# A change to a kernel

A Trainium2 kernel in Tile. Each change is traced through the code before it is run; then its result is given, and at the end why.

## The inputs

From the reference program:

~~~python
D_MODEL = 2048
BATCH = 1
SEQ = 256
DEPTH = 4
N_MIXERS = 3
EPS = 1e-6
BLOCK = 128
NEG_INF = -1e30
N_BUCKETS = 32
MAX_DISTANCE = 128
N_BIAS_HEADS = 32
MEM_LEN = 256
MEM_HEADS = 4
MEM_HEAD_DIM = 256
MEM_WIDTH = MEM_HEADS * MEM_HEAD_DIM
SELF_WIDTH = D_MODEL
BRANCH_WIDTH = SELF_WIDTH + MEM_WIDTH
A_HEADS = 16
A_Q_LORA = 1536
A_KV_LORA = 512
A_NOPE = 128
A_ROPE = 64
A_V = 128
ROPE_THETA = 10000.0
A_IN = A_Q_LORA + A_KV_LORA + A_ROPE + MEM_WIDTH + BRANCH_WIDTH
B_HEADS = N_BIAS_HEADS
B_KV_HEADS = 4
B_HEAD_DIM = 64
IDX_HEADS = 16
IDX_DIM = 64
IDX_TOPK_MAX = 256
B_IN = (B_HEADS * B_HEAD_DIM + 2 * B_KV_HEADS * B_HEAD_DIM + IDX_HEADS * IDX_DIM
        + IDX_DIM + IDX_HEADS + MEM_WIDTH + BRANCH_WIDTH)
C_HEADS = N_BIAS_HEADS
C_KV_HEADS = 4
C_HEAD_DIM = 64
WINDOW = 128
C_IN = C_HEADS * C_HEAD_DIM + 2 * C_KV_HEADS * C_HEAD_DIM + MEM_WIDTH + BRANCH_WIDTH
N_A = (DEPTH + 2) // 3
N_B = (DEPTH + 1) // 3
N_C = DEPTH // 3
_drawn_inputs = setup_inputs
def setup_inputs(seed: int = 0) -> dict:
    key = jax.random.key(seed)
    ks = jax.random.split(key, 16)
    nrm = jax.random.normal
    f32 = jnp.float32
    return {
        "x": nrm(ks[0], (BATCH, SEQ, D_MODEL), f32),
        "mem": nrm(ks[1], (BATCH, MEM_LEN, D_MODEL), f32),
        "norm_in": 1.0 + 0.02 * nrm(ks[2], (DEPTH, D_MODEL), f32),
        "final_norm": 1.0 + 0.02 * nrm(ks[3], (D_MODEL,), f32),
        "mem_norm": 1.0 + 0.02 * nrm(ks[4], (D_MODEL,), f32),
        "rel_bias": 0.2 * nrm(ks[5], (N_BUCKETS, N_BIAS_HEADS), f32),
        "w_in_a": nrm(ks[6], (N_A, D_MODEL, A_IN), f32) * D_MODEL ** -0.5,
        "a_q_norm": 1.0 + 0.02 * nrm(ks[7], (N_A, A_Q_LORA), f32),
        "w_uq": nrm(ks[8], (N_A, A_Q_LORA, A_HEADS * (A_NOPE + A_ROPE)), f32) * A_Q_LORA ** -0.5,
        "a_kv_norm": 1.0 + 0.02 * nrm(ks[9], (N_A, A_KV_LORA), f32),
        "w_ukv": nrm(ks[10], (N_A, A_KV_LORA, A_HEADS * (A_NOPE + A_V)), f32) * A_KV_LORA ** -0.5,
        "w_in_b": nrm(ks[11], (N_B, D_MODEL, B_IN), f32) * D_MODEL ** -0.5,
        "w_in_c": nrm(ks[12], (N_C, D_MODEL, C_IN), f32) * D_MODEL ** -0.5,
        "c_sinks": nrm(ks[13], (N_C, C_HEADS), f32),
        "w_mem_kv": nrm(ks[14], (DEPTH, D_MODEL, 2 * MEM_WIDTH), f32) * D_MODEL ** -0.5,
        "w_out": nrm(ks[15], (DEPTH, BRANCH_WIDTH, D_MODEL), f32) * BRANCH_WIDTH ** -0.5,
    }
def setup_inputs(seed=0):
    import zlib
    import numpy as np
    out = dict(_drawn_inputs(seed))
    spreads = {}
    factors = {'norm_in': 3.601,
     'final_norm': 2.943,
     'mem_norm': 8.0,
     'a_q_norm': 8.0,
     'a_kv_norm': 8.0,
     'c_sinks': 5.247}
    for name, (base, spread) in spreads.items():
        noise = np.random.default_rng([zlib.crc32(name.encode()), seed]).standard_normal(out[name].shape)
        drawn = base * np.exp(spread * noise) if base else spread * noise
        out[name] = __import__('jax').numpy.asarray(drawn.astype(out[name].dtype))
    for name, factor in factors.items():
        out[name] = (out[name] * factor).astype(out[name].dtype)
    return out
~~~

## The kernel

This version passes the check below. Parts that the changes do not touch are left out, as marked.

~~~python
import math
from contextlib import ExitStack
import concourse.bass as bass
import concourse.tile as tile
from concourse import mybir
from concourse._compat import with_exitstack
F32 = mybir.dt.float32
F32R = mybir.dt.float32r
I32 = mybir.dt.int32
AF = mybir.ActivationFunctionType
OP = mybir.AluOpType
AX = mybir.AxisListType
P = 128
HALF = 64
S = 256
D = 2048
EPS = 1e-6
NEG = -1e30
TAKEN = -3e38
BIG = 3e38
A_QL, A_KVL, A_ROPE, A_NOPE = 1536, 512, 64, 128
MEMW = 1024
ST = 2
N_TAB = 384
PQ, AUX, WR, PT, WARM = 5, 4, 5, 4, 9
@with_exitstack
def kernel_body(ctx: ExitStack, tc: tile.TileContext, a: dict, out: bass.AP,
                             kinds=(0, 1, 2, 0)):
    nc = tc.nc
    depth = len(kinds)
    cst = ctx.enter_context(tc.tile_pool(name="cst", bufs=1))
    wp = ctx.enter_context(tc.tile_pool(name="wp", bufs=1))
    act = ctx.enter_context(tc.tile_pool(name="act", bufs=1))
    wk = ctx.enter_context(tc.tile_pool(name="wk", bufs=1))
    ps = ctx.enter_context(tc.tile_pool(name="ps", bufs=1, space=bass.MemoryType.PSUM))
    dr = ctx.enter_context(tc.tile_pool(name="dr", bufs=1, space=bass.MemoryType.DRAM))
    def misc(name, dt=F32):
        return ps.tile([P, 512], dt, name=name, tag="mp", bufs=4)
    def tmp(name, n=512, dt=F32):
        return wk.tile([P, n], dt, name=name, tag=f"t{n}", bufs=3)
    def small(name, n, dt=F32, bufs=None):
        return wk.tile([P, n], dt, name=name, tag=f"s{n}" if bufs is None else name,
                       bufs=bufs or 6)
    def f32(ap):
        return ap.bitcast(F32)
    def part_tile(dt=F32R):
        return wk.tile([P, 512], dt, name="hl", tag="hl", bufs=2)
    def copy_act(o, i, scale=1.0):
        inst = nc.scalar.activation(o, i, AF.Copy, scale=scale)
        if pinned:
            tc.keep_in_program_order(inst)
    pinned = []
    def split(hi, lo, src):
        copy_act(hi, src)
        nc.vector.tensor_sub(lo, src, f32(hi))
    x = [cst.tile([P, D], F32, name=f"x{t}") for t in range(2)]
    xin = a["x"].rearrange("b (t p) d -> t p (b d)", p=P)
    min_ = a["mem"].rearrange("b (t p) d -> t p (b d)", p=P)
    gvec = cst.tile([P, P], F32, name="gvec")
    tc.keep_in_program_order(nc.scalar.dma_start(gvec, a["l_norms"]))
    class Features:
        def __init__(self, src, c):
            self.q = act.tile([P, 4, S], F32, name="ft", tag="pq", bufs=PQ)
            self.src = src[:, 4 * c:4 * c + 4, :]
        def load(self, h):
            tc.keep_in_program_order(
                nc.sync.dma_start(self.q[:, 2 * h:2 * h + 2, :], self.src[:, 2 * h:2 * h + 2, :]))
    mft = [Features(a["l_mem"], c) for c in range(4)]
    mft[0].load(0)
    ident = cst.tile([P, P], F32, name="ident")
    warm = small("warm", 2)
    nc.vector.memset(warm, 0.0)
    tc.keep_in_program_order(nc.scalar.activation(warm, warm, AF.Exp))
    identr = cst.tile([P, P], F32R, name="identr")
    ones = cst.tile([P, P], F32, name="ones")
    nc.vector.memset(ones, 1.0)
    wu = misc("wu")
    for _ in range(WARM):
        nc.tensor.matmul(wu[:, :P], ones, ones, start=True, stop=True)
    caus = cst.tile([P, S], F32, name="caus")
    cos = cst.tile([P, 2, A_ROPE], F32, name="cos")
    sin = cst.tile([P, 2, A_ROPE], F32, name="sin")
    nsink = cst.tile([P, 16], F32, name="nsink")
    def first_rows(c):
        for t in range(2):
            cs = slice(c * 512, (c + 1) * 512)
            tc.keep_in_program_order(nc.sync.dma_start(x[t][:, cs], xin[t][:, cs]))
    def late_constants():
        tc.keep_in_program_order(nc.gpsimd.dma_start(caus, a["c_caus"]))
        tc.keep_in_program_order(nc.gpsimd.dma_start(cos, a["c_cos"].rearrange("(t p) d -> p t d", p=P)))
        tc.keep_in_program_order(nc.gpsimd.dma_start(sin, a["c_sin"].rearrange("(t p) d -> p t d", p=P)))
        tc.keep_in_program_order(nc.gpsimd.dma_start(nsink, a["l_sinks"]))
        nc.vector.tensor_scalar(nsink, nsink, -1.0, None, op0=OP.mult)
    flat = [dr.tile([32, N_TAB], F32, name=f"flat{v}") for v in range(2)]
    tabs = [[dr.tile([HALF, 8, N_TAB], F32, name=f"tab{v}{g}") for g in range(4)] for v in range(2)]
    def bias_table(v):
        oh = wk.tile([32, N_TAB], F32, name="oh", tag="t512", bufs=3)
        tc.keep_in_program_order(nc.gpsimd.dma_start(oh, a["c_onehot"]))
        rb = wk.tile([32, 32], F32, name="rb", tag="rb", bufs=1)
        tc.keep_in_program_order(nc.gpsimd.dma_start(rb, a["rel_bias"]))
        mk = wk.tile([32, N_TAB], F32, name=f"mk{v}", tag="t512", bufs=3)
        tc.keep_in_program_order(nc.gpsimd.dma_start(mk, a["c_tabmask"][v]))
        pt = misc("pt")
        nc.tensor.matmul(pt[:32, :N_TAB], rb, oh, start=True, stop=True)
        tb = act.tile([P, 2, 4, S], F32, name=f"tb{v}", tag="y", bufs=2)[:32, 0, :2, :].rearrange(
# ... lines 106 to 108 left out
    def table_copies(v, g):
        src = bass.AP(tensor=flat[v].tensor, offset=flat[v].offset + g * 8 * N_TAB,
                      ap=[[0, HALF], [1, 8 * N_TAB]])
        tc.keep_in_program_order(nc.gpsimd.dma_start(tabs[v][g].rearrange("p h n -> p (h n)"), src))
    def not_before(col):
        tc.keep_in_program_order(nc.gpsimd.tensor_copy(small("tick", 1), col))
    def rsqrt_mean(dst, ssq, n):
        m = ssq.shape[-1]
        v = small("rv", m)
        nc.vector.tensor_scalar(v, ssq, 1.0 / n, EPS, op0=OP.mult, op1=OP.add)
        i0 = small("ri", m, I32)
        nc.vector.tensor_scalar(i0, v.bitcast(I32), 1, None, op0=OP.arith_shift_right)
        i1 = small("rj", m, I32)
        nc.vector.tensor_scalar(i1, i0, -1.0, float(0x5F3759DF), op0=OP.mult, op1=OP.add)
        y = i1.bitcast(F32)
        for it in range(3):
            u = small("ru", m)
            nc.vector.scalar_tensor_tensor(u, y, -0.5, y, op0=OP.mult, op1=OP.mult)
            w = small("rw", m)
            nc.vector.tensor_mul(w, u, v)
            y2 = dst if it == 2 else small("ry", m)
            nc.vector.scalar_tensor_tensor(y2, w, 1.5, y, op0=OP.add, op1=OP.mult)
            y = y2
    def spread(dst, cols):
        pr = misc("spr")
        for t in range(2):
            dg = wk.tile([P, S], F32, name="dg", tag="z", bufs=3)[:, :P]
            nc.vector.tensor_scalar(dg, ident, cols[:, t:t + 1], None, op0=OP.mult)
            nc.tensor.matmul(pr[:, t * P:(t + 1) * P], ones, dg, start=True, stop=True)
        nc.vector.tensor_copy(dst, pr[:, :S])
    def to_features(dst, t, src, gcol, n=4):
        tp = misc("tp")
        for j in range(n):
            nc.tensor.transpose(tp[:, j * P:(j + 1) * P], src[:, j * P:(j + 1) * P], ident)
        xg = tmp("xg")
        nc.vector.tensor_mul(xg[:, :n * P].rearrange("p (j c) -> p j c", j=n),
                             tp[:, :n * P].rearrange("p (j c) -> p j c", j=n),
                             gvec[:, gcol:gcol + n][:, :, None].to_broadcast([P, n, P]))
        sl = slice(t * P, (t + 1) * P)
        g3 = xg[:, :n * P].rearrange("p (j c) -> p j c", j=n)
        split(dst[:, 0, :n, sl], dst[:, 1, :n, sl], g3)
    def weighted_parts(dst, src, k, gcol):
        g = gvec[:, gcol + k:gcol + k + 1]
        copy_act(dst[:, 0, k, :], src[:, k, :], scale=g)
        nc.vector.scalar_tensor_tensor(dst[:, 1, k, :], src[:, k, :], g, f32(dst)[:, 0, k, :],
                                       op0=OP.mult, op1=OP.subtract)
    def square_sum(col, src):
        junk = tmp("junk")
        return nc.scalar.activation(junk[:, :src.shape[-1]], src, AF.Square, accum_out=col)
    def stage(w, k0, m, cols, each=None):
        n = cols[1] if len(cols) == 2 else cols[1] * cols[4]
        wr = wp.tile([P, ST * 512], F32, name="wr", tag="wr", bufs=WR)
        src = w[k0 * P:(k0 + m) * P, :].rearrange("(k p) n -> p k n", p=P)
        dst = wr[:, :m * n].rearrange("p (k n) -> p k n", k=m)
        if each is not None:
            for k in range(m):
                tc.keep_in_program_order(nc.sync.dma_start(dst[:, k, :], src[:, k, cols[0]:cols[0] + n]))
                each(k0 + k)
        elif len(cols) == 2:
            nc.sync.dma_start(dst, src[:, :, cols[0]:cols[0] + n])
        else:
            c0, r, step, off, width = cols
            for k in range(m):
# ... lines 172 to 176 left out
    def other_work():
        for _ in range(2):
            if steps and next(steps[0], None) is None:
                steps.pop(0)
    def parts_of(wr, c0, n):
        wh = wp.tile([P, 512], F32R, name="wh", tag="wh", bufs=3)
        wl = wp.tile([P, 512], F32R, name="wl", tag="wl", bufs=3)
        with tc.high_priority(offset=1000):
            split(wh[:, :n], wl[:, :n], wr[:, c0:c0 + n])
        return wh, wl
    def rows_by(xt, kts, w, k0, cols, name, prepare=None, each=None):
        acc = [ps.tile([P, 512], F32, name=f"acc_{name}{t}", tag="acc", bufs=4) for t in range(2)]
        for s in range(0, kts, ST):
# ... lines 190 to 192 left out
            for k in range(m):
                if prepare is not None:
                    prepare(s + k)
                wh, wl = parts_of(wr, k * n, n)
                q = xt[(s + k) // 4]
                for t in range(2):
                    xh, xl = (q[:, v, (s + k) % 4, t * P:(t + 1) * P] for v in range(2))
                    first, last = s + k == 0, s + k == kts - 1
                    nc.tensor.matmul(acc[t][:, :n], xh, wh[:, :n], start=first, stop=False)
                    nc.tensor.matmul(acc[t][:, :n], xh, wl[:, :n], start=False, stop=False)
                    nc.tensor.matmul(acc[t][:, :n], xl, wh[:, :n], start=False, stop=last)
        return acc
    def columns_by(xt, kts, w, k0, cols, name):
        acc = [ps.tile([P, 2, S], F32, name=f"acc_{name}{j}", tag="acc", bufs=4) for j in range(2)]
# ... lines 207 to 224 left out
    def columns_of(xt, kts, w, c0, tiles, name):
        acc = [ps.tile([P, 512], F32, name=f"acc_{name}{j}", tag="acc", bufs=4) for j in range(len(tiles))]
# ... lines 227 to 244 left out
    def total(acc, name="z"):
        z = wk.tile([P, S], F32, name=name, tag="z", bufs=3)
        copy_act(z, acc[:, 1, :])
        nc.vector.tensor_add(z, z, acc[:, 0, :])
        return z
    def head_parts(dst, acc):
        for j in range(2):
            copy_act(dst[:, 0, j, :], acc[j][:, 0, :])
            z = wk.tile([P, S], F32, name="zl", tag="z", bufs=3)
            nc.vector.tensor_sub(z, acc[j][:, 0, :], f32(dst)[:, 0, j, :])
            nc.vector.tensor_add(dst[:, 1, j, :], z, acc[j][:, 1, :])
    class Norm:
        def __init__(self, layer):
            self.layer = layer
            self.ss = small("xss", 8, bufs=2)
            self.at = []
        def chunk(self, c):
            q = act.tile([P, 2, 4, S], F32R, name="xT", tag="xT", bufs=4)
            self.at.append(q)
            for t in range(2):
                src = x[t][:, c * 512:(c + 1) * 512]
                to_features(q, t, src, 64 + self.layer * 16 + c * 4)
                square_sum(self.ss[:, t * 4 + c:t * 4 + c + 1], src)
        def first_chunk(self, c):
# ... lines 269 to 274 left out
            q = act.tile([P, 2, 4, S], F32R, name="xT", tag="xT", bufs=4)
# ... lines 276 to 289 left out
        def finish(self):
            s2 = small("xs2", 2)
            nc.vector.tensor_reduce(s2, self.ss.rearrange("p (t c) -> p t c", t=2), AX.X, OP.add)
            self.rstd = small("xr", 2, bufs=3)
            rsqrt_mean(self.rstd, s2, D)
            self.eighth = small("x8", 2, bufs=3)
            nc.vector.tensor_scalar(self.eighth, self.rstd, 0.125, None, op0=OP.mult)
            half = small("xh", 2)
            nc.vector.tensor_scalar(half, self.rstd, 0.5, None, op0=OP.mult)
            self.half = wk.tile([P, S], F32, name="half", tag="half", bufs=1)
            spread(self.half, half)
        def col(self, which, t):
            return getattr(self, which)[:, t:t + 1]
    mkT = [[dr.tile([P, 2, 2, S], F32R, name=f"mkT{i}{h}") for h in range(4)] for i in range(depth)]
    mv = [[dr.tile([P, 2, 2, 512], F32R, name=f"mv{i}{p}") for p in range(2)] for i in range(depth)]
    def memory():
        mrstd = cst.tile([P, 2], F32, name="mrstd")
        m16 = cst.tile([P, 2], F32, name="m16")
        mbc = act.tile([P, S], F32, name="mbc", tag="kr", bufs=1)
        mT = [act.tile([P, 2, 4, S], F32R, name="mT", tag=f"big{c}") for c in range(4)]
        mss = small("mss", 8, bufs=2)
        def each(k):
            if k % 2 and k < 15:
                mft[(k + 1) // 4].load((k + 1) // 2 % 2)
            if k == 15:
                tc.keep_in_program_order(nc.sync.dma_start(ident, a["c_ident"]))
                nc.vector.tensor_copy(identr, ident)
        def prepare(k):
            c = k // 4
            weighted_parts(mT[c], mft[c].q, k % 4, c * 4)
        def memory_rows(c):
            q = act.tile([P, 2, 512], F32, name="mrow", tag="pq", bufs=PQ)
            for t in range(2):
                tc.keep_in_program_order(
                    nc.sync.dma_start(q[:, t, :], min_[t][:, c * 512:(c + 1) * 512]))
            return q
        def row_scales(mrow):
            for c in range(4):
                for t in range(2):
                    square_sum(mss[:, t * 4 + c:t * 4 + c + 1], mrow[c][:, t, :])
            s2 = small("ms2", 2)
            nc.vector.tensor_reduce(s2, mss.rearrange("p (t c) -> p t c", t=2), AX.X, OP.add)
            rsqrt_mean(mrstd, s2, D)
            nc.vector.tensor_scalar(m16, mrstd, 0.0625, None, op0=OP.mult)
            spread(mbc, m16)
        def values(i, p_, acc):
            v = [act.tile([P, 2, 512], F32R, name="mv", tag="aux", bufs=AUX) for z in range(2)]
            for t in range(2):
                sc = mrstd[:, t:t + 1]
                copy_act(v[0][:, t, :], acc[t], scale=sc)
                nc.vector.scalar_tensor_tensor(v[1][:, t, :], acc[t], sc, f32(v[0])[:, t, :],
                                               op0=OP.mult, op1=OP.subtract)
            for z in range(2):
                nc.gpsimd.dma_start(mv[i][p_][:, z], v[z])
        def keys(i, h, acc):
            kT = act.tile([P, 2, 2, S], F32R, name="mkT", tag="pq", bufs=PQ)
            for j in range(2):
                z = total(acc[j])
                zs = wk.tile([P, S], F32, name="zs", tag="z", bufs=3)
                nc.vector.tensor_mul(zs, z, mbc)
                split(kT[:, 0, j, :], kT[:, 1, j, :], zs)
            nc.gpsimd.dma_start(mkT[i][h], kT)
# ... lines 352 to 376 left out
    def transposed(dst, srcs, c0=0):
        for i0 in range(0, len(srcs), 4):
            i1 = min(len(srcs), i0 + 4)
            tp = misc("tr", F32R)
            for i in range(i0, i1):
                nc.tensor.transpose(tp[:, (i - i0) * P:(i - i0 + 1) * P], srcs[i], identr)
            copy_act(dst(i0, i1), f32(tp)[:, :(i1 - i0) * P].rearrange("p (j c) -> p j c", c=P)[:, :, c0:])
    def four_heads(dst, rows_):
        tp = misc("tr")
        for t in range(2):
            for p in range(2):
                c = (2 * p + t) * P
                nc.tensor.transpose(tp[:, c:c + P], rows_[t][:, p * P:(p + 1) * P], ident)
        for h, main, low in ((0, slice(0, 64), slice(64, P)), (1, slice(64, P), slice(0, 64))):
            feats = tp[main].rearrange("p (j c) -> p j c", j=2)
            copy_act(dst[main, h::2, :], feats)
            nc.vector.tensor_sub(dst[low, h::2, :], feats, f32(dst)[main, h::2, :])
    def gate(nm, w, c0):
        gT = act.tile([P, 4, S], F32, name="gT", tag="gT", bufs=2)
        for h in range(2):
            acc = columns_by(nm.at, 16, w, 0, (c0 + h * S, S), "g")
            for j in range(2):
                z = total(acc[j])
                hz = wk.tile([P, S], F32, name="hz", tag="z", bufs=3)
                nc.vector.tensor_mul(hz, z, nm.half)
                th = wk.tile([P, S], F32, name="th", tag="e", bufs=4)
                nc.scalar.activation(th, hz, AF.Tanh)
                nc.vector.scalar_tensor_tensor(gT[:, 2 * h + j, :], th, 1.0, hz, op0=OP.add, op1=OP.mult)
        return gT
    def gated(y, o, gT, j):
        yt = tmp("yt")
        nc.vector.tensor_mul(yt, o, gT[:, j:j + 2, :].rearrange("p a b -> p (a b)"))
        y3 = yt.rearrange("p (a b) -> p a b", a=2)
        split(y[:, 0, j:j + 2, :], y[:, 1, j:j + 2, :], y3)
    def normalized(e, r, n):
        copy_act(e[:, :n], e[:, :n], scale=r)
    def weights_T(es, blocks):
        tp = misc("ptp")
        for i, (b, k) in enumerate(blocks):
            nc.tensor.transpose(tp[:, i * P:(i + 1) * P], es[b][:, k * P:(k + 1) * P], ident)
        return tp
    def spare(i, name, dt=F32):
        return wk.tile([P, 512], dt, name=name, tag=f"spare{i}", bufs=1)
    def attend(o, v, pT):
        for n_, (l, r_) in enumerate(((v[0], pT[0]), (v[0], pT[1]), (v[1], pT[0]))):
            nc.tensor.matmul(o, l, r_, start=n_ == 0, stop=False)
        nc.tensor.matmul(o[:, P:], v[2], pT[2], start=False, stop=True)
    def masked_softmax(score, bias, scale):
        es = []
        mn, sm = small("mn", 2), small("sm", 2)
        for b in range(2):
            n = (b + 1) * P
            sp = score(b)
            u = wk.tile([P, S], F32, name="u", tag="e", bufs=4)
# ... lines 431 to 436 left out
            e = wk.tile([P, S], F32, name="e", tag="e", bufs=4)
# ... lines 438 to 447 left out
    def memory_project(nm, i, w, mq0, g0, part, behind):
# ... lines 449 to 451 left out
        v = [act.tile([P, 2, 512], F32R, name="mvr", tag="aux", bufs=AUX) for z in range(2)]
# ... lines 453 to 455 left out
        for h in range(2):
            k = act.tile([P, 2, 2, S], F32R, name="mkr", tag="pq", bufs=PQ)
# ... lines 458 to 460 left out
            q = act.tile([P, 2, 2, S], F32R, name="mqT", tag="pq", bufs=PQ)
# ... lines 462 to 464 left out
    def memory_attend(nm, kT, v, qT, gT):
        y = act.tile([P, 2, 4, S], F32R, name="y", tag="y", bufs=2)
        for h in range(2):
            es = []
            mn, sm = small("mn", 2), small("sm", 2)
            for b in range(2):
# ... lines 471 to 479 left out
                e = wk.tile([P, S], F32, name="e", tag="e", bufs=4)
# ... lines 481 to 488 left out
            pH, pL = (wk.tile([P, 768], F32R, name="pT", tag="pT", bufs=PT)[:, :512] for z in range(2))
# ... lines 490 to 499 left out
    def rope(dst, src, t, n):
        cb = cos[:, t, None, :].to_broadcast([P, n, A_ROPE])
        q = A_ROPE // 2
        rot = wk.tile([P, 4, A_ROPE], F32, name="rot", tag="rot", bufs=1)[:, :n]
        nc.vector.tensor_mul(rot[:, :, :q], src[:, :, q:], sin[:, t, None, :q].to_broadcast([P, n, q]))
        nc.vector.tensor_mul(rot[:, :, q:], src[:, :, :q], sin[:, t, None, q:].to_broadcast([P, n, q]))
        nc.vector.tensor_mul(dst, src, cb)
        nc.vector.tensor_add(dst, dst, rot)
    class Latent:
        def __init__(self, nm, i, j):
            self.nm, self.i, self.j = nm, i, j
            self.w = a["w_in_a"][j]
            self.mq0 = A_QL + A_KVL + A_ROPE
            self.g0 = self.mq0 + MEMW
        def first(self):
            nm, w, j = self.nm, self.w, self.j
            self.cT = [act.tile([P, 2, 4, S], F32R, name=f"cT{c}", tag=f"big{c}")
                       for c in range(4)]
            acc1 = rows_by(nm.at, 16, w, 0, (A_QL, 288), "kva")
            rows_ = act.tile([P, 2, 512], F32, name="ckv", tag="aux", bufs=AUX)
# ... lines 520 to 523 left out
            self.kr = act.tile([P, 2, S], F32R, name="kr", tag="kr", bufs=1)
            for t in range(2):
                copy_act(rows_[:, t, 288:], acc2[t][:, :224], scale=nm.col("rstd", t))
                square_sum(ks[:, t:t + 1], rows_[:, t, :])
                raw = wk.tile([P, S], F32, name="krw", tag="z", bufs=3)
                copy_act(raw[:, :A_ROPE], acc2[t][:, 224:288], scale=nm.col("rstd", t))
                kr = wk.tile([P, 1, A_ROPE], F32, name="krr", tag="krr", bufs=1)
# ... lines 531 to 542 left out
            for c in range(6):
                acc = columns_by(nm.at, 16, w, 0, (c * 256, 256), "cq")
                for m in range(2):
                    n = 2 * c + m
                    z = total(acc[m])
                    s1 = sq if n == 0 else wk.tile([P, S], F32, name="cq1", tag="e", bufs=4)
# ... lines 549 to 554 left out
                    nc.vector.scalar_tensor_tensor(lo, z, gc, f32(hi), op0=OP.mult, op1=OP.subtract)
            pr = misc("cqp")
            for t in range(2):
                nc.tensor.matmul(pr[:, t:t + 1], sq[:, t * P:(t + 1) * P], ones[:, :1], start=True, stop=True)
# ... lines 559 to 567 left out
            for z, sg in zip(self.scale, (1.0, -1.0)):
                nc.vector.tensor_scalar(z, qr, sg * (A_NOPE + A_ROPE) ** -0.5, None, op0=OP.mult)
        def rotary(self, g):
            self.qr = [act.tile([P, 4, S], F32R, name="qrT", tag="aux", bufs=AUX) for z in range(2)]
            acc = rows_by(self.cT[:3], 12, a["w_uq"][self.j], 0, (g * 768, 8, 192, A_NOPE, A_ROPE), "qr")
            for z in range(2):
                rows_ = []
                for t in range(2):
                    rr = wk.tile([P, 4, A_ROPE], F32, name="qrr", tag="z", bufs=3)
                    rope(rr, acc[t][:, z * S:(z + 1) * S].rearrange("p (h d) -> p h d", h=4), t, 4)
                    rows_.append(rr.rearrange("p h d -> p (h d)"))
                four_heads(self.qr[z], rows_)
        def project(self, g):
            j = self.j
            wq, wkv = a["w_uq"][j], a["w_ukv"][j]
            qn, kn = [], []
            v = act.tile([P, 2, 512], F32R, name="va", tag="aux", bufs=AUX)
            vf = spare(g % 2, "vf")
            for half in range(2):
                acc = columns_by(self.cT[:3], 12, wq, 0, (g * 768 + half * 384, 2, 192, 0, A_NOPE), "qn")
                q = act.tile([P, 2, 2, S], F32R, name="qn", tag="pq", bufs=PQ)
                head_parts(q, acc)
                qn.append(q)
            for half in range(2):
                acc = columns_by(self.cT[3:], 4, wkv, 0, (g * 1024 + half * 512, 2, 256, 0, A_NOPE), "kn")
                k = act.tile([P, 2, 2, S], F32R, name="kn", tag="pq", bufs=PQ)
                head_parts(k, acc)
                kn.append(k)
            acc = rows_by(self.cT[3:], 4, wkv, 0, (g * 1024, 4, 256, A_NOPE, A_NOPE), "va")
            split(v[:, 0, :], v[:, 1, :], acc[0])
            copy_act(vf, acc[1])
            if g % 2 == 0:
                self.rotary(g)
            return qn, self.qr[g % 2], kn, (v[:, 0], v[:, 1], vf), gate(self.nm, self.w, self.g0 + g * 512)
        def attend(self, qn, qr, kn, v, gT):
            y = act.tile([P, 2, 4, S], F32R, name="y", tag="y", bufs=2)
            for h in range(4):
                def score(b):
                    sp = misc("sp")
                    qs = slice(b * P, (b + 1) * P)
                    q, k, z = qn[h // 2], kn[h // 2], h % 2
                    if b == 0:
                        seq = [(q[:, 0, z, qs], k[:, :, z, :P]), (q[:, 1, z, qs], k[:, :, z, :P]),
                               (qr[:, h, qs], self.kr[:, :, :P])]
                    else:
                        seq = [(q[:, 0, z, qs], k[:, 0, z, :]), (q[:, 0, z, qs], k[:, 1, z, :]),
                               (q[:, 1, z, qs], k[:, 0, z, :]),
                               (qr[:, h, qs], self.kr[:, 0, :]), (qr[:, h, qs], self.kr[:, 1, :])]
                    for n_, (l, r_) in enumerate(seq):
                        nc.tensor.matmul(sp[:, :S], l, r_, start=n_ == 0, stop=n_ == len(seq) - 1)
                    return sp
                tp = masked_softmax(score, lambda b, n: caus[:, S - n:], self.scale)
                pT = wk.tile([P, 768], F32R, name="pT", tag="pT", bufs=PT)
                pT = pT[:, :S], pT[:, S:2 * S], tmp("pf")[:, :P]
                split(pT[0], pT[1], tp[:, :S])
                copy_act(pT[2], tp[:, S:S + P])
                if h % 2 == 0:
                    o = misc("o")
                attend(o[:, (h % 2) * S:(h % 2 + 1) * S],
                       [z[:, h * P:(h + 1) * P] for z in v], pT)
                if h % 2 == 1:
                    gated(y, o, gT, h - 1)
            return y
    class Grouped:
        def __init__(self, nm, i, sparse):
            self.nm, self.i, self.sparse = nm, i, sparse
            self.w = a["w_in_b"][0] if sparse else a["w_in_c"][0]
            self.kv0 = 2048
            self.mq0 = 2560 + (1104 if sparse else 0)
            self.g0 = self.mq0 + MEMW
        def first(self):
            nm, w = self.nm, self.w
            acc = rows_by(nm.at, 16, w, 0, (self.kv0, 512), "kv")
            self.k = act.tile([P, 4, 2, S], F32R, name="kd", tag="big0")
            self.v = act.tile([P, 2, S], F32, name="vs", tag="aux", bufs=AUX)
            for t in range(2):
                sc = nm.col("rstd", t)
                self.dup(lambda i0, i1: self.k.rearrange("p g v s -> p (g v) s")
                         [:, i0:i1, t * P:(t + 1) * P], acc[t][:, :S], sc, 4)
                copy_act(self.v[:, t, :], acc[t][:, S:], scale=sc)
            if self.sparse:
                steps.append(self.select())
        def dup(self, dst, src, sc, n):
            s3 = src.rearrange("p (g d) -> p g d", g=n)
            for g0 in range(0, n, 2):
                m = min(2, n - g0)
                hl = part_tile()[:].rearrange("p (g v e d) -> p g v e d", g=2, v=2, e=2)
                for d in range(2):
                    copy_act(hl[:, :m, 0, d, :], s3[:, g0:g0 + m], scale=sc)
                    nc.vector.scalar_tensor_tensor(hl[:, :m, 1, d, :], s3[:, g0:g0 + m], sc,
                                                   f32(hl)[:, :m, 0, d, :], op0=OP.mult, op1=OP.subtract)
                transposed(lambda i0, i1: dst(2 * g0 + i0, 2 * g0 + i1),
                           [hl[:, g, v].rearrange("p a b -> p (a b)")
                            for g in range(m) for v in range(2)])
        def select(self):
            nm, w = self.nm, self.w
            iqT = [act.tile([P, 16, (64, P)[b]], F32R, name=f"iqT{b}", tag=f"big{2 - b}") for b in range(2)]
            ikd = act.tile([P, 2, S], F32R, name="ikd", tag="kr", bufs=1)
            iw = small("iw", 32, bufs=2)
            for h0 in range(0, 16, 4):
                tiles = [(0, P, 64), (P, P, 64)] + ([(S, 80, 0)] if h0 == 12 else [])
                acc = columns_of(nm.at, 16, w, 2560 + h0 * 64, tiles, "iq")
                z = tmp("zi")[:, :384].rearrange("p (j c) -> p j c", j=2)
                for j in range(2):
                    copy_act(z[:, j, :], acc[j][:, 192:384])
# ... lines 673 to 684 left out
        def indexer_keys(self, ikd, iw, acc):
            nm = self.nm
            z = wk.tile([P, S], F32, name="z", tag="z", bufs=3)
            copy_act(z[:80], acc[:80, S:])
            nc.vector.tensor_add(z[:80], z[:80], acc[:80, :S])
            tp = misc("tp")
            for t in range(2):
                nc.tensor.transpose(tp[:, t * P:t * P + 80], z[:80, t * P:(t + 1) * P], ident[:80, :80])
            for t in range(2):
                copy_act(iw[:, t * 16:(t + 1) * 16], tp[:, t * P + 64:t * P + 80], scale=nm.col("rstd", t))
                nc.vector.tensor_scalar(iw[:, t * 16:(t + 1) * 16], iw[:, t * 16:(t + 1) * 16],
                                        nm.col("rstd", t), 0.25, op0=OP.mult, op1=OP.mult)
            zs = wk.tile([P, S], F32, name="zs", tag="z", bufs=3)
            nc.vector.scalar_tensor_tensor(zs[:64], z[:64], 2.0, nm.half[:64], op0=OP.mult, op1=OP.mult)
            for rows in (slice(0, 64), slice(64, P)):
                copy_act(ikd[rows, 0, :], zs[:64])
                nc.vector.tensor_sub(ikd[rows, 1, :], zs[:64], f32(ikd)[:64, 0, :])
        def selection(self, iqT, ikd, iw, iw2):
            self.sel = act.tile([P, 3, S], F32, name="sel", tag="aux", bufs=AUX)
            for b in range(2):
                n = (b + 1) * P
                rows = slice(0, P) if b else slice(64, P)
                both = spare(0, "sco")
                sco = [both[:, z * S:(z + 1) * S] for z in range(2)]
                cur = 0
                for h in range((8, 16)[b]):
                    sp = misc("isp")
                    rl = wk.tile([P, S], F32, name="rl", tag="e", bufs=4)
                    if b == 0:
                        nc.tensor.matmul(sp[:, :S], iqT[0][:, 2 * h:2 * h + 2, :].rearrange("p h c -> p (h c)"),
                                         ikd[:, :, :P], start=True, stop=True)
                        lo = wk.tile([P, S], F32, name="isl", tag="z", bufs=3)
# ... lines 717 to 719 left out
                        c = iw2[:, h:h + 1]
                    else:
                        for v in range(2):
                            nc.tensor.matmul(sp[:, :S], iqT[1][:, h, :], ikd[:, v, :],
# ... lines 724 to 726 left out
                    if h == 0:
                        nc.vector.tensor_scalar(sco[0][:, :n], rl[:, :n], c, None, op0=OP.mult)
                    else:
                        nc.vector.scalar_tensor_tensor(sco[1 - cur][:, :n], rl[:, :n], c,
                                                       sco[cur][:, :n], op0=OP.mult, op1=OP.add)
                        cur = 1 - cur
                    yield True
                if b == 0:
                    even = wk.tile([P, S], F32, name="isl", tag="z", bufs=3)
# ... lines 736 to 745 left out
                for q in ((1,), (2, 3))[b]:
                    own = slice(q % 2 * HALF, q % 2 * HALF + HALF)
                    for at in (slice(0, HALF), slice(HALF, P)):
                        nc.vector.tensor_scalar(self.sel[at, q - 1, :(q + 1) * HALF],
                                                sco[cur][own, :(q + 1) * HALF], -2e38, NEG,
                                                op0=OP.is_gt, op1=OP.mult)
        def heads_by_columns(self, dst, acc):
            zs = part_tile(F32)[:].rearrange("p (j c) -> p j c", j=2)
            for j in range(2):
                copy_act(zs[:, j, :], acc[j][:, 1, :])
                nc.vector.tensor_add(zs[:, j, :], zs[:, j, :], acc[j][:, 0, :])
            eighth = self.nm.half[:, None, :].to_broadcast([P, 2, S])
            nc.vector.scalar_tensor_tensor(zs, zs, 0.25, eighth, op0=OP.mult, op1=OP.mult)
            z4 = zs.rearrange("p j (q c) -> p j q c", q=4)
            for e, main, low in ((0, slice(0, 64), slice(64, P)), (1, slice(64, P), slice(0, 64))):
                at = dst[:, e].rearrange("p q j c -> p j q c")
                copy_act(at[main], z4[main])
                nc.vector.tensor_sub(at[low], z4[main], f32(at)[main])
        def project(self, g):
            nm = self.nm
            q = [act.tile([P, 2, 4, 2, HALF], F32R, name="qS", tag="pq", bufs=PQ) for z in range(2)]
            for z in range(2):
                acc = columns_by(nm.at, 16, self.w, 0, (g * 512 + z * S, S), "q")
                self.heads_by_columns(q[z], acc)
            bm = act.tile([P, 2, 2, S], F32, name="bm", tag=f"big{3 - g % 2}")
            tab = tabs[0 if self.sparse else 1][g]
            for j in range(2):
                for z in range(2):
                    nc.gpsimd.dma_start(
                        bm[j * HALF:(j + 1) * HALF, z],
                        bass.AP(tensor=tab.tensor, offset=tab.offset + HALF - 1 + (4 * z + 2 * j) * N_TAB,
                                ap=[[8 * N_TAB - 1, HALF], [N_TAB, 2], [1, S]]))
            return g, q, bm, gate(nm, self.w, self.g0 + g * 512)
        def attend(self, g, q, bm, gT):
            while steps:
                other_work()
            y = act.tile([P, 2, 4, S], F32R, name="y", tag="y", bufs=2)
            pT = [[self.head_pair(g, z, e, q[z][:, e], bm[:, z, e]) for e in range(2)] for z in range(2)]
            for z in range(2):
                o = misc("o")
                for t in range(2):
                    for e in (1, 0):
                        tc.keep_in_program_order(nc.tensor.matmul(
                            o[HALF * e:HALF * e + HALF, t * P:t * P + (512, S)[t]],
                            self.v[:, t, g * HALF:(g + 1) * HALF],
                            pT[z][e][:, (S, 0)[t]:(768, S)[t]], start=t == 0, stop=t == 1))
                yt = tmp("yt")
                y4 = yt.rearrange("p (j q c) -> p q j c", j=2, q=4)
                o4 = o.rearrange("p (q j c) -> p q j c", q=4, j=2)
                g4 = gT[:, 2 * z:2 * z + 2, :].rearrange("p j (q c) -> p q j c", q=4)
                for j in range(2):
                    nc.vector.tensor_mul(y4[:, 1:, j], o4[:, :3, j], g4[:, 1:, j])
                nc.vector.tensor_mul(y4[:, 0], o4[:, 3], g4[:, 0])
                split(y[:, 0, 2 * z:2 * z + 2, :], y[:, 1, 2 * z:2 * z + 2, :],
                      yt.rearrange("p (a b) -> p a b", a=2))
            return y
        def head_pair(self, g, z, e, q, bm):
            swa = not self.sparse
            col = g * 4 + z * 2 + e
            nsk = nsink[:, col:col + 1] if swa else BIG
            pT = wk.tile([P, 768], F32, name="pT", tag="pT", bufs=PT)
            nc.gpsimd.memset(pT[HALF:, :P], 0.0)
            nc.gpsimd.memset(pT[HALF:, 640:], 0.0)
            if swa:
                nc.gpsimd.memset(pT[:HALF, 512:640], 0.0)
            mn, sm = small("mn", 4), small("sm", 4)
            both = wk.tile([P, S], F32, name="u", tag="e", bufs=4)
            one = wk.tile([P, S], F32, name="u", tag="e", bufs=4)
            last = wk.tile([P, S], F32, name="u", tag="e", bufs=4)
            if swa:
                es = [both[:, :HALF], one[:, :P], last[:, :192], both[:, HALF:]]
            else:
                es = [both[:, 192:], one[:, :P], both[:, :192], last]
            for n, e_ in enumerate(es):
                k0, k1 = (HALF if swa and n == 3 else 0), (n + 1) * HALF
                m = k1 - k0
                sp = misc("sp")
                nc.tensor.matmul(sp[:, :2 * m], q[:, n].rearrange("p j c -> p (j c)"),
                                 self.k[:, g, :, k0:k1], start=True, stop=True)
                c0 = (3 - n) * HALF + k0
                bi = bm[:, c0:]
                if n and not swa:
                    bs = wk.tile([P, S], F32, name="bs", tag="z", bufs=3)
                    nc.vector.tensor_add(bs[:, :m], bi, self.sel[:, n - 1, :m])
                    bi = bs[:, :m]
                nc.vector.tensor_add(e_, sp[:, m:2 * m], bi)
                nc.vector.tensor_tensor_reduce(e_, sp[:, :m], e_, -1.0, nsk, op0=OP.add, op1=OP.min,
                                               accum_out=mn[:, n:n + 1])
                nc.scalar.activation(e_, e_, AF.Exp, bias=mn[:, n:n + 1], scale=-1.0,
                                     accum_out=sm[:, n:n + 1])
            r = small("rc", 4)
            if swa:
                d = small("sd", 4)
                nc.vector.tensor_scalar(d, mn, nsk, None, op0=OP.subtract)
                e2 = small("se", 4)
                nc.scalar.activation(e2, d, AF.Exp)
                s3 = small("sa", 4)
                nc.vector.tensor_add(s3, sm, e2)
                sm = s3
            nc.vector.reciprocal(r, sm)
            for n, e_ in enumerate(es):
                copy_act(e_, e_, scale=r[:, n:n + 1])
            tp, te = misc("ptp"), misc("pte")
            if swa:
                srcs, ends = (last[:, P:192], both[:, P:], one[:, :P], last[:, :P]), both[:, :P]
            else:
                srcs, ends = (None, last[:, P:], one[:, :P], both[:, :P], last[:, :P]), both[:, P:]
            c = 0
            for src in srcs:
                if src is None:
                    continue
                nc.tensor.transpose(tp[:src.shape[-1], c:c + P], src, ident)
                c += P
            nc.tensor.transpose(te[:, :P], ends, ident)
            if swa:
                copy_act(pT[:HALF, :P], tp[:HALF, :P])
                copy_act(pT[:, P:512], tp[:, P:])
                copy_act(pT[:HALF, 640:], te[:HALF, :P])
                copy_act(pT[HALF:, 512:640], te[HALF:, :P])
            else:
                copy_act(pT[:, P:640], tp)
                copy_act(pT[:HALF, :P], te[:HALF, :P])
                copy_act(pT[:HALF, 640:], te[HALF:, :P])
            return pT
    def last_out(w, part, y):
        fg = act.tile([P, D], F32, name="fg", tag="big2")
        fn = a["final_norm"]
        nc.gpsimd.dma_start(fg, bass.AP(tensor=fn.tensor, offset=fn.offset, ap=[[0, P], [1, D]]))
        xg = [act.tile([P, D], F32, name="xg", tag=f"big{t}") for t in range(2)]
        f4 = small("fs4", 10, bufs=1)
        ov = out.rearrange("b (t p) d -> t p (b d)", p=P)
        def add(c0, n, t, acc, col):
            xs = x[t][:, c0:c0 + n]
            inst = nc.vector.tensor_add(xs, xs, acc)
            return inst.ins, square_sum(f4[:, t * 5 + col:t * 5 + col + 1], xs).ins
        def weigh(engine, c0, n, t):
            cs = slice(c0, c0 + n)
            return engine.tensor_mul(xg[t][:, cs], x[t][:, cs], fg[:, cs])
        def products(acc, t, k, wh, wl):
            xh, xl = (y[:, v, k, t * P:(t + 1) * P] for v in range(2))
            tc.keep_in_program_order(nc.tensor.matmul(acc, xh, wh, start=k == 0, stop=False))
            tc.keep_in_program_order(nc.tensor.matmul(acc, xh, wl, start=False, stop=False))
            tc.keep_in_program_order(nc.tensor.matmul(acc, xl, wh, start=False, stop=k == 3))
        pin = tc.keep_in_program_order
        def summed(t, n):
            ss = small("fss", 1)
            pin(nc.vector.tensor_reduce(ss, f4[:, t * 5:t * 5 + n], AX.X, OP.add))
            return ss
        def shares(ss):
            e, h = small("fe", 1), small("fh", 1)
            pin(nc.vector.tensor_scalar(e, ss, 1.0 / D, EPS, op0=OP.mult, op1=OP.add))
            pin(nc.vector.tensor_scalar(h, ss, -0.5 / D, -0.5 * EPS, op0=OP.mult, op1=OP.add))
            return e, h
        def rsqrt_of(col, e, h):
            q = small("fq", 1)
            pin(nc.scalar.activation(q, col, AF.Sqrt, bias=e, scale=1.0 / D))
            v = small("fv", 1)
            pin(nc.vector.tensor_scalar(v, col, -0.5 / D, h, op0=OP.mult, op1=OP.add))
            r = small("fr", 1)
            pin(nc.vector.reciprocal(r, q))
            u = small("fu", 1)
            pin(nc.vector.scalar_tensor_tensor(u, r, v, r, op0=OP.mult, op1=OP.mult))
            r2 = small("fy", 1)
            inst = nc.vector.scalar_tensor_tensor(r2, u, 1.5, r, op0=OP.add, op1=OP.mult)
            pin(inst)
            return r2, inst
        def write(t, r, pieces):
            for e, c0, c1 in pieces:
                piece = xg[t][:, c0:c1]
                if e == 0:
                    nc.vector.tensor_scalar(piece, piece, r, None, op0=OP.mult)
                    nc.sync.dma_start(ov[t][:, c0:c1], piece)
                else:
                    copy_act(piece, piece, scale=r)
                    nc.scalar.dma_start(ov[t][:, c0:c1], piece)
# ... lines 921 to 923 left out
        for m in range(4):
            q = act.tile([P, 2, 4, S], F32R, name="wk", tag="xT", bufs=4)[:].rearrange("p a b c -> p (a b c)") \
# ... lines 926 to 928 left out
        for c in range(2):
            acc = rows_by([y], 4, w, part * 4, (c * 512, 512), "wo")
            for t in range(2):
                add(c * 512, 512, t, acc[t], c)
        pin(nc.scalar.activation(warm, warm, AF.Sqrt))
        acc = [ps.tile([P, 512], F32, name="acc_wo2", tag="acc", bufs=4) for c in range(5)]
# ... lines 935 to 945 left out
        for c in range(2):
            add(1024 + c * 512, 512, 0, acc[c], 2 + c)
            if c == 1:
                e, h = shares(summed(0, 3))
            pin(weigh(nc.vector, 1024 + c * 512, 512, 0))
        r, inst = rsqrt_of(f4[:, 3:4], e, h)
        write(0, r, ((0, 0, 1024), (1, 1024, 2048)))
        add(1024, 512, 1, acc[2], 2)
        weigh(nc.vector, 1024, 512, 1)
        add(1536, S, 1, acc[3][:, :S], 3)
        weigh(nc.vector, 1536, S, 1)
        ss = summed(1, 4)
        with tc.issue_after(inst.ins):
            add(1536 + S, S, 1, acc[4][:, :S], 4)
        e, h = shares(ss)
        pin(weigh(nc.vector, 1536 + S, S, 1))
# ... lines 962 to 964 left out
    split_w = [dr.tile([P, 4, 2, S], F32R, name=f"sw{m}") for m in range(4)]
    def split_ahead(w, part):
        pin = tc.keep_in_program_order
        def load(n):
            q = part_tile()[:].rearrange("p (v c) -> p v c", v=2)
            k, c0 = part * 4 + n // 2 % 4, 1024 + n // 8 * 512 + n % 2 * S
            pin(nc.gpsimd.dma_start(f32(q)[:, 1, :], w[k * P:(k + 1) * P, c0:c0 + S]))
            return q
# ... lines 973 to 989 left out
    for i in range(depth):
        kind = kinds[i]
        mixer = Latent(nm, i, kinds[:i].count(0)) if kind == 0 else Grouped(nm, i, kind == 1)
        mixer.first()
        if i == depth - 1:
            steps.append(split_ahead(a["w_out"][i], 5))
        nxt = Norm(i + 1) if i + 1 < depth else None
        def w_out(part, y, last):
            for c in range(4):
                acc = rows_by([y], 4, a["w_out"][i], part * 4, (c * 512, 512), "wo")
                for t in range(2):
                    xs = x[t][:, c * 512:(c + 1) * 512]
                    nc.vector.tensor_add(xs, xs, acc[t])
                if c == 0 and copies:
                    not_before(xs[:, :1])
                    table_copies(*copies.pop(0))
                if last and nxt is not None:
                    nxt.chunk(c)
        pending = None
        order = [4, 0, 1, 2, 3, 5]
        for n_, part in enumerate(order):
            if part >= 4:
                y = memory_attend(*memory_project(nm, i, mixer.w, mixer.mq0, mixer.g0, part - 4,
                                                  f32(mixer.k[:, 0] if kind else mixer.kr)[:, 0, :1]))
            else:
                y = mixer.attend(*mixer.project(part))
            if pending is not None:
                w_out(*pending, False)
            pending = (part, y)
        if nxt is None:
            last_out(a["w_out"][i], *pending)
        else:
            w_out(*pending, True)
            nxt.finish()
            nm = nxt
def _constants():
    import numpy as np
    f = np.float32
    ident = np.eye(P, dtype=f)
    rel = np.maximum(255 - np.arange(N_TAB), 0)
    nf = np.maximum(rel, 1).astype(f)
# ... lines 1031 to 1041 left out
    c, s = np.cos(ang).astype(f), np.sin(ang).astype(f)
    return {"c_ident": ident, "c_onehot": onehot, "c_tabmask": tabmask, "c_caus": caus,
            "c_cos": np.concatenate([c, c], 1), "c_sin": np.concatenate([-s, s], 1)}
def _laid_out(inputs):
    import numpy as np
    def features(v):
        return np.asarray(v)[0].T.reshape(D // P, P, S).transpose(1, 0, 2)
    norms = np.zeros((P, P), np.float32)
    for name, o in (("mem_norm", 0), ("a_q_norm", 32), ("a_kv_norm", 56), ("norm_in", 64)):
        v = np.asarray(inputs[name]).reshape(-1, P)
        norms[o:o + len(v)] = v
    sinks = np.asarray(inputs["c_sinks"]).reshape(4, 2, 2, 2).transpose(2, 0, 1, 3).reshape(2, 16)
    return {"l_x": features(inputs["x"]), "l_mem": features(inputs["mem"]), "l_norms": norms.T,
            "l_sinks": np.repeat(sinks, HALF, axis=0)}
_INS = ["x", "mem", "final_norm", "rel_bias", "w_in_a", "w_uq",
        "w_ukv", "w_in_b", "w_in_c", "w_mem_kv", "w_out"]
def kernel(**inputs):
# ... lines 1059 to 1066 left out
    for name, v in ([(n, inputs[n]) for n in _INS] + list(_laid_out(inputs).items())
# ... lines 1068 to 1070 left out
        args[name] = nc.dram_tensor(f"in_{name}_dram", v.shape, _mybir.dt.from_np(v.dtype),
                                    kind="ExternalInput").ap()
    out = nc.dram_tensor("out_0_dram", (1, S, D), _mybir.dt.float32, kind="ExternalOutput").ap()
# ... lines 1074 to 1078 left out
~~~

## The check

Each version is built for the chip and then run in the instruction-level simulator with its race detector on. The run must end, and the outputs must be finite and agree with the reference within bounds. A version can fail by a data race, a semaphore race, a deadlock, NaN or inf, wrong values, a read of memory that it has not written, or a refusal by the build. The simulator fills memory that was never written with NaN and refuses most reads of bytes that still belong to an earlier tile. Tile gives a tile its slot at its first write; tiles of one tag take their slots in the order in which the code first writes them, while other ready work may be reordered; a deadlock over slots is found when the kernel is built. The race detector takes semaphore waits and drains, with what follows from them, as order. Queue order serves between TensorE's matmuls and transposes, except in the row-tile case below; on another engine it does not order a compute instruction's write after an earlier compute instruction's read, whatever the distance. It also counts as data races, when nothing orders them, two engines on one PSUM bank and 32-partition quadrant, reads included; two matmuls from different row tiles of one tiling mode into one bank and quadrant; and two Pool instructions in which different Q7 cores both read or both write the same 16 partitions, the cores being counted from each operand's start partition. A wait on an engine's compute instruction covers its earlier compute instructions. Most reads of SBUF or PSUM bytes last written under another tensor's name are refused, padding included.

## Change 1, to the kernel above

~~~diff
--- before.py
+++ after.py
@@ -43,6 +43,9 @@
                        bufs=bufs or 6)
     def f32(ap):
         return ap.bitcast(F32)
+    def turn(o, i):
+        n = i.shape[0]
+        nc.tensor.transpose(o.bitcast(F32R), i, identr[:n, :n])
     def part_tile(dt=F32R):
         return wk.tile([P, 512], dt, name="hl", tag="hl", bufs=2)
     def copy_act(o, i, scale=1.0):
@@ -780,7 +783,8 @@
             while steps:
                 other_work()
             y = act.tile([P, 2, 4, S], F32R, name="y", tag="y", bufs=2)
-            pT = [[self.head_pair(g, z, e, q[z][:, e], bm[:, z, e]) for e in range(2)] for z in range(2)]
+            em = act.tile([P, 2, 3, S], F32R, name="em", tag="big1")
+            pT = [[self.head_pair(g, z, e, q[z][:, e], bm[:, z, e], em[:, e]) for e in range(2)] for z in range(2)]
             for z in range(2):
                 o = misc("o")
                 for t in range(2):
@@ -799,7 +803,7 @@
                 split(y[:, 0, 2 * z:2 * z + 2, :], y[:, 1, 2 * z:2 * z + 2, :],
                       yt.rearrange("p (a b) -> p a b", a=2))
             return y
-        def head_pair(self, g, z, e, q, bm):
+        def head_pair(self, g, z, e, q, bm, em):
             swa = not self.sparse
             col = g * 4 + z * 2 + e
             nsk = nsink[:, col:col + 1] if swa else BIG
@@ -845,7 +849,21 @@
             nc.vector.reciprocal(r, sm)
             for n, e_ in enumerate(es):
                 copy_act(e_, e_, scale=r[:, n:n + 1])
+            moved = []
+            for e_ in (both, one, last):
+                m_ = em[:, len(moved)]
+                w_ = P if e_ is one else 192 if swa and e_ is last else S
+                tc.keep_in_program_order(nc.scalar.dma_start(f32(m_)[:, :w_], e_[:, :w_]))
+                moved.append(m_)
+            one_ = one
+            both, one, last = moved
             tp, te = misc("ptp"), misc("pte")
+            same = None
+            if g == z == e == 0 and not swa:
+                full = misc("full")
+                nc.tensor.transpose(full[:, :P], one_[:, :P], ident)
+                same = tmp("same")
+                copy_act(same[:, :P], full[:, :P])
             if swa:
                 srcs, ends = (last[:, P:192], both[:, P:], one[:, :P], last[:, :P]), both[:, :P]
             else:
@@ -854,9 +872,13 @@
             for src in srcs:
                 if src is None:
                     continue
-                nc.tensor.transpose(tp[:src.shape[-1], c:c + P], src, ident)
+                turn(tp[:src.shape[-1], c:c + P], src)
                 c += P
-            nc.tensor.transpose(te[:, :P], ends, ident)
+            turn(te[:, :P], ends)
+            if same is not None:
+                nc.vector.tensor_sub(same[:, P:2 * P], tp[:, P:2 * P], same[:, :P])
+                nc.vector.scalar_tensor_tensor(x[0][:, :P], same[:, P:2 * P], 1e9, x[0][:, :P],
+                                               op0=OP.mult, op1=OP.add)
             if swa:
                 copy_act(pT[:HALF, :P], tp[:HALF, :P])
                 copy_act(pT[:, P:512], tp[:, P:])
~~~

### Trace

1. The diff in order:
 - `turn(o, i)`: a TensorE transpose with `o.bitcast(F32R)` as output and `identr[:n, :n]` as identity.
 - `Grouped.attend`: new tile `em` F32R [128, 2, 3, 256], pool `act`, tag `big1`; slice `em[:, e]` goes to each `head_pair`.
 - `head_pair`: gains the parameter `em`.
 - After normalization: three DMAs on the scalar queue from `both`, `one`, `last` (tag `e`) into `em`; the three names are rebound to em slices.
 - New `full` (PSUM tag `mp`) and `same` (tag `t512`), once per sparse layer.
 - Five transposes go through `turn`; before them the full-fp32 transpose fills `full`.
 - `same[:, P:2P]` takes a difference, and `x[0][:, :P]` takes it times 1e9.

2. Space. `em` takes 2·3·256·4 = 6144 bytes per partition. The tag `big1` already holds `mT`, `[P, 2, 4, S]`, which is 8192 bytes. A tag is sized to its largest tile, so nothing grows. `full` is one bank of the existing four-slot `mp` tag, and `same` shares `t512`.

3. Who else holds `big1` while `em` wants it? In the sparse layer `iqT[1]` has `tag=f"big{2 - b}"`, which for b=1 is `big1`. Its last readers are the selection matmuls. The loop `while steps: other_work()` exhausts the generators before `em` is created, so its last read precedes em's first write in the code. `self.k` is in `big0`, and `bm` uses `big{3 - g % 2}`, which is big3 or big2. The next `em`, at g=1, needs the one from g=0 released; its last readers are the transposes of the (z=1, e=1) pair, already emitted. Layer 3's `cT1` comes after the last `em`. Part of `select` is left out, but the printed tags are enough here. No cycle over this slot appears.

4. Are all bytes that the DMAs read written under those names? Sparse: `both[:, 192:]` and `both[:, :192]` cover 256, `one[:, :P]` covers 128, and `last` covers 256. The widths are 256, 128, 256. Windowed: `both[:, :64]` with `both[:, 64:]` covers 256 (n=3 has k0=64, k1=256, m=192), `one` 128, `last` 192. The widths are 256, 128, 192. The expression `P if e_ is one else 192 if swa and e_ is last else S` yields these, and `one` is rebound only after the loop.

5. Are all bytes read from `em` written? Windowed reads are last 128..191 and 0..127, both 0..255, one 0..127; sparse reads are last 0..255, both 0..255, one 0..127. Each range lies inside its DMA's width, and the write goes through `f32(m_)`, a bitcast view of the same tile.

6. Reuse inside one `em`: (z=0, e=0) writes slice 0, (0,1) slice 1, (1,0) slice 0 again, (1,1) slice 1. Could the z=1 DMA overwrite bytes that the z=0 transposes still read? Both are accesses to one tile, so Tile records the write after read and emits the semaphore. The transpose after each DMA likewise waits for its completion. The Trainium skill says only the full completion count shows that DMA data has landed; Tile generates that wait.

7. Slots of tag `e`: four buffers, three held per pair. The next pair needs three, of which one is free until the DMAs complete. These DMAs depend on the pair's own `copy_act`, on em's slot and, for z=1, on the z=0 transposes that read the same slice, all earlier in the code. For the first sparse pair `one_` has one more reader, the fp32 transpose into `full`, also earlier. Pinning adds only program order among scalar instructions. This does not wait on itself.

8. PSUM slots: `tp`, `te` and `full` are created in that order, but the slot comes at first write, and `full` is written first. Three tiles at most fit four slots; the score tiles are released by their reductions. The three live tiles have separate banks. ScalarE copies `full` while TensorE may write `tp`: another bank. VectorE reads `tp` for the difference while ScalarE copies `tp` into `pT`: one bank, two engines, a pair that Tile serializes within a tensor.

9. Legality of the DMAs: the source tile is F32 and the destination view is F32, so no cast is asked of the scalar queue, which is HWDGE. That matters, since a float32r destination would count as a cast and HWDGE may not cast. The two-dimensional slices keep partitions in dim 0.

10. Legality of the transposes: input, identity and output view are all F32R. The function `transposed` already uses F32R in, `identr` and an F32R PSUM tile. One source is 64 columns wide, output `tp[:64, 0:128]` at partition 0, column tile 0; the old fp32 form had the same shape. Would the builder demand that an instruction rounding to F32R wrote the operand? The writer is a DMA in F32. No printed line decides this, so it stays a modest risk.

11. The difference: sparse `srcs` skip None and place last at c=0 and `one[:, :P]` at c=128, so `tp[:, P:2*P]` holds the transpose of the same normalized block as `full`. The comparison is of like with like. `tensor_sub` has one PSUM input, which VectorE may take. `g == z == e == 0` holds once, and swa is false only in layer 1.

12. Is the difference exactly zero? `one` holds unrounded fp32. The idiom `copy_act(hi, src)` followed by `src - f32(hi)` shows that a write as F32R drops bits. Here the DMA moves raw F32 bits, so no rounding occurs on the way in. The transposes remain: if one rounds, an entry near 0.01 is off by perhaps 1e-6 and x moves by about 1e3, plainly wrong. If it passes bits, the added term is 0·1e9 and x is unchanged. The Trainium skill says that transposes write the input dtype uncast, in a transpose mode of the matmul. That favors a bit-exact move for a 4-byte element, though it does not state it for float32r by name.

13. The write to `x[0][:, :P]` falls after layer 1's norm has read x and before `w_out` adds to it; Tile orders those by the tile. With zero difference the residual is exact. `pT` then gets the same values as before.

14. Weighing: slots, ranges, order and banks close. The riskiest new access is the F32R transpose of unrounded em data; the line that decides is `tensor_sub(same[:, P:2 * P], ...)` amplified by 1e9. Wrong values come first if the transpose rounds, with a refusal of the unrounded operand second. The transpose mode's uncast output makes a pass the likelier outcome, without certainty.

Verdict before the run: it passes the check (chance of passing: 60 in 100).

### Result

The version passed the check. It also gave the right result on a Trainium2 chip.

## Why change 1 passed

A near version was refused by the build:

~~~text
ValueError: only gpsimd can initiate dmas that cast (dtypes that differ, or float32r to float32r), but attempted to cast in_=AP(tensor=Tile(name='u_13038', shape=VecI64([128, 256]), dtype=dt.float32r, base_partition=0, manual_sbuf_range=None, manual_base_name=None, donated_from=None), offset=0, ap=[[256, 128], [1, 256]], const_val=None, runtime_checks=(), dep_tracking_offset=None) to out=AP(tensor=Tile(name='em_13073', shape=VecI64([128, 256]), dtype=dt.float32r, base_partition=0, manual_sbuf_range=None, manual_base_name=None, donated_from=None), offset=0, ap=[[256, 128], [1, 256]], const_val=None, runtime_checks=(), dep_tracking_offset=None)
[cut]
~~~

From that version to this one:

~~~diff
--- before.py
+++ after.py
@@ -784,5 +784,6 @@
                 other_work()
             y = act.tile([P, 2, 4, S], F32R, name="y", tag="y", bufs=2)
-            pT = [[self.head_pair(g, z, e, q[z][:, e], bm[:, z, e]) for e in range(2)] for z in range(2)]
+            em = act.tile([P, 2, 3, S], F32R, name="em", tag="big1")
+            pT = [[self.head_pair(g, z, e, q[z][:, e], bm[:, z, e], em[:, e]) for e in range(2)] for z in range(2)]
             for z in range(2):
                 o = misc("o")
@@ -803,5 +804,5 @@
                       yt.rearrange("p (a b) -> p a b", a=2))
             return y
-        def head_pair(self, g, z, e, q, bm):
+        def head_pair(self, g, z, e, q, bm, em):
             swa = not self.sparse
             col = g * 4 + z * 2 + e
@@ -851,7 +852,7 @@
             moved = []
             for e_ in (both, one, last):
-                m_ = wk.tile([P, S], F32R, name="em", tag="em", bufs=3)
+                m_ = em[:, len(moved)]
                 w_ = P if e_ is one else 192 if swa and e_ is last else S
-                tc.keep_in_program_order(nc.scalar.dma_start(m_[:, :w_], e_.bitcast(F32R)[:, :w_]))
+                tc.keep_in_program_order(nc.scalar.dma_start(f32(m_)[:, :w_], e_[:, :w_]))
                 moved.append(m_)
             one_ = one
~~~

The easiest place to break was the move of the normalized weights into `em`. The new line is `nc.scalar.dma_start(f32(m_)[:, :w_], e_[:, :w_])`: the source tile is F32 and the destination is viewed as F32, so the DMA casts nothing and the scalar queue may issue it. The near version wrote `nc.scalar.dma_start(m_[:, :w_], e_.bitcast(F32R)[:, :w_])`, float32r on both sides. Its message states the rule: "only gpsimd can initiate dmas that cast (dtypes that differ, or float32r to float32r)". The Trainium skill agrees: a float32r source is read as float32, so a float32r destination always casts, and casting belongs to SWDGE.

The DMA also leaves all fp32 bits in a tile declared F32R, and `turn` transposes it in F32R. The line `nc.vector.scalar_tensor_tensor(x[0][:, :P], same[:, P:2 * P], 1e9, x[0][:, :P],` magnifies any difference from the fp32 transpose `full` into the residual. Since the run passed, and the chip gave the right result, the tested block very likely came through the F32R transpose with its bits intact. Only one sparse pair is probed.

The storage also holds: `em` takes 6144 bytes under `big1`, which `mT` already sizes at 8192, and `while steps:` drains the selection first.

The trace in hindsight. Steps 9 and 12 decided it: the F32 views avoid the cast, and the probe's difference has to be zero. The guard `g == z == e == 0 and not swa` holds once per sparse layer, as step 1 says. The numbers recount: 6144 against 8192 bytes, widths 256, 128, 256 and 256, 128, 192, column 128 for the `one` block. The result settles two doubts: the builder accepted an F32R transpose of bytes that an F32 DMA wrote (step 10), and no rounding showed in the probed block (step 12). Step 12 rested partly on a guess. Step 3 rested on printed tags, with part of `select` left out.

To carry over. When a DMA on the sync or scalar queue fills a float32r tile, check the dtype of both views at the call: float32r to float32r is refused as a cast, while a float32 view on each side is a plain copy.
